# A change to a kernel

A Trainium2 kernel in raw Bass for eight cores. Each change is traced through the code before it is run; then its result is given, and at the end why.

## The inputs

From the reference program:

~~~python
D_MODEL = 1024
BATCH = 2
SEQ = 8192
DEPTH = 1
POOL_WIDTH = D_MODEL // 2
POOL_WINDOWS = (2, 4, 8, 16)
POOL_GROUPS = len(POOL_WINDOWS)
POOL_GROUP_WIDTH = POOL_WIDTH // POOL_GROUPS
HEAD_DIM = 64
N_Q_HEADS = (D_MODEL // 2) // HEAD_DIM
N_KV_HEADS = 2
GQA_GROUP = N_Q_HEADS // N_KV_HEADS
ATTN_WIDTH = N_Q_HEADS * HEAD_DIM
KV_WIDTH = N_KV_HEADS * HEAD_DIM
WINDOW = 128
BLOCK = 128
ROPE_THETA = 10000.0
N_BRANCHES = 2
RMS_EPS = 1e-5
IN_WIDTHS = (POOL_WIDTH, POOL_WIDTH, ATTN_WIDTH, KV_WIDTH, KV_WIDTH, ATTN_WIDTH, N_BRANCHES * D_MODEL)
IN_COLS = int(sum(IN_WIDTHS))
SPLIT_POINTS = [int(v) for v in np.cumsum(IN_WIDTHS)[:-1]]
def setup_inputs(seed: int = 0) -> dict:
    key = jax.random.key(seed)
    ks = jax.random.split(key, 11)
    f32 = jnp.float32
    x = jax.random.normal(ks[0], (BATCH, SEQ, D_MODEL), f32)
    norm_gain = 1.0 + 0.02 * jax.random.normal(ks[1], (DEPTH, D_MODEL), f32)
    w_in = jax.random.normal(ks[2], (DEPTH, D_MODEL, IN_COLS), f32) * D_MODEL ** -0.5
    pool_w = jax.random.normal(ks[3], (DEPTH, POOL_GROUPS, POOL_GROUP_WIDTH, POOL_GROUP_WIDTH), f32) * POOL_GROUP_WIDTH ** -0.5
    pool_scale = 1.0 + 0.1 * jax.random.normal(ks[4], (DEPTH, POOL_WIDTH), f32)
    attn_sinks = 0.5 * jax.random.normal(ks[5], (DEPTH, N_Q_HEADS), f32)
    w_branch_pool = jax.random.normal(ks[6], (DEPTH, POOL_WIDTH, D_MODEL), f32) * POOL_WIDTH ** -0.5
    w_branch_attn = jax.random.normal(ks[7], (DEPTH, ATTN_WIDTH, D_MODEL), f32) * ATTN_WIDTH ** -0.5
    w_out = jax.random.normal(ks[8], (DEPTH, D_MODEL, D_MODEL), f32) * D_MODEL ** -0.5
    final_gain = 1.0 + 0.02 * jax.random.normal(ks[9], (D_MODEL,), f32)
    return {"x": x, "norm_gain": norm_gain, "w_in": w_in, "pool_w": pool_w,
            "pool_scale": pool_scale, "attn_sinks": attn_sinks,
            "w_branch_pool": w_branch_pool, "w_branch_attn": w_branch_attn,
            "w_out": w_out, "final_gain": final_gain}
~~~

## The kernel

This version passes the check below. Parts that the changes do not touch are left out, as marked.

~~~python
import contextlib
import numpy as np
import concourse.bass as bass
import concourse.mybir as mybir
from concourse.bass_utils import run_bass_kernel_spmd
F32 = mybir.dt.float32
BF16 = mybir.dt.bfloat16
AF = mybir.ActivationFunctionType
ALU = mybir.AluOpType
NCORES = 8
D = 1024
SEQ = 8192
T = 2048
W = 512
NS = T // W
NT = 4
IN_COLS = 4352
RMS_EPS = 1e-5
C_K, C_V, C_PU, C_Q, C_Z, C_PZ, C_G0, C_G1 = 0, 128, 256, 768, 1280, 1792, 2304, 3328
CS_GAIN, CS_PSC, CS_SINK, CS_INVC, CS_NEGH, NCST = 0, 8, 12, 20, 84, 85
HALO = -1
class Plan:
    def __init__(self):
        self.steps = []
        self.nth = {}
        self.bank = {}
        self.held = {}
        self.count = {}
        self.free = list(range(8))
        self.holder = {}
    def add(self, *st):
        n = self.count.get(st[0], 0) + 1
        self.count[st[0]] = n
        self.nth[st] = n
        self.steps.append(st)
        return st
    def one(self, *st):
        for b in self.free:
            if b >= 4:
                break
        else:
            b = self.free[0]
        self.free.remove(b)
        self.bank[st] = b
        self.held[st] = [self.holder[b]] if b in self.holder else []
        self.holder[b] = st
        return self.add(*st)
    def two(self, *st):
        best = None
        for p in (0, 2, 4, 6):
            if p in self.free and p + 1 in self.free:
                age = max(self.free.index(p), self.free.index(p + 1)) + (100 if p >= 4 else 0)
                if best is None or age < best[0]:
                    best = (age, p)
        p = best[1]
        self.bank[st] = p
        self.held[st] = []
        for b in (p, p + 1):
            self.free.remove(b)
            if b in self.holder and self.holder[b] not in self.held[st]:
                self.held[st].append(self.holder[b])
            self.holder[b] = st
        return self.add(*st)
    def give(self, st):
        b = self.bank[st]
        self.free.append(b)
        if st[0] in ("S", "PV", "O"):
            self.free.append(b + 1)
def make_plan():
    pl = Plan()
    def chunk(*st):
        pl.give(pl.one(*st))
    def norm_tile(s, t):
        chunk("TR", s, t)
# ... lines 75 to 115 left out
    def a2(s):
        for c in range(4):
            chunk("QK", s, c)
            yield ("pf" if (s == 0 and c == 1) else None)
        yield
        chunk("PU", s, 0)
        pl.add("PF", s, 0)
        yield
    def pz(s, g):
        chunk("PZ", s, g)
        pl.add("PW", s, g)
    def b(s):
# ... lines 128 to 132 left out
        for t in range(NT):
# ... lines 134 to 147 left out
            if t < 3:
                chunk("PU", s, t + 1)
                pfin = t + 1
            yield
            pl.add("PV1", s, t)
            pl.add("FD", s, t)
            pl.give(pv)
            pend = True
            yield
        yield
        chunk("FT", s, 3)
        yield
    def m(s):
        for oc in range(8):
            if oc == 2:
                yield "pf"
            chunk("G0", s, oc)
            yield
            chunk("G1", s, oc)
            yield
            bp = pl.one("BP", s, oc)
            ba = pl.one("BA", s, oc)
            pl.give(bp)
            pl.give(ba)
            yield
    def o(s):
        yield
        for t in range(NT):
            pl.add("LR", s, t)
            y = pl.two("O", s, t)
            pl.add("O0", s, t)
            if t > 0:
                pl.add("OE", s, t - 1)
            yield
            pl.add("O1", s, t)
            pl.give(y)
            yield
        pl.add("OE", s, 3)
        yield
    def chain(*gs):
        for g in gs:
            yield from g
    def drive(gens, ahead=None, on_qfree=None):
        gens = [g if isinstance(g, tuple) else (g, 1) for g in gens]
        while gens:
            for ent in list(gens):
                for _ in range(ent[1]):
                    try:
                        said = next(ent[0])
                    except StopIteration:
                        gens.remove(ent)
                        break
                    if said == "pf" and ahead is not None:
                        next(ahead)
                    if said == "qfree" and on_qfree is not None:
                        gens.append((on_qfree, 1))
    pl.add("SQ", HALO, 0)
    pl.add("CP", HALO, 0)
    norm_tile(HALO, 0)
# ... lines 207 to 221 left out
def build_program():
    nc = bass.Bass("TRN2", target_bir_lowering=False)
    def din(name, shape):
        return nc.dram_tensor(name, list(shape), F32, kind="ExternalInput").ap()
# ... lines 226 to 239 left out
    out_c = nc.dram_tensor("out_c", [T, D], F32, kind="ExternalOutput").ap()
    pl = make_plan()
    nth, held, bankof = pl.nth, pl.held, pl.bank
    es = contextlib.ExitStack()
    def sb(name, shape, dt):
        return es.enter_context(nc.sbuf_tensor("sb_" + name, list(shape), dt))
    sems = {}
    def sem(name):
        if name not in sems:
            sems[name] = es.enter_context(nc.semaphore("s_" + name))
        return sems[name]
    with es:
# ... lines 252 to 257 left out
        cst = sb("cst", [128, NCST], F32)
        fg = sb("fg", [128, D], F32)
# ... lines 260 to 274 left out
        PT = [sb(f"PT{i}", [128, 2, 4, 128], BF16) for i in range(2)]
        go = [sb(f"go{i}", [128, 512], BF16) for i in range(2)]
        goT = [sb(f"goT{i}", [128, 4, W], BF16) for i in range(2)]
        pu = sb("pu", [128, 16 + W], F32)
        pA = sb("pA", [128, 16 + W], F32)
        pB = sb("pB", [128, 16 + W], F32)
        csh, snh = pA[:, 0:128], pB[:, 0:128]
        hist = sb("hist", [128, 4, 16], F32)
        pooled = sb("pooled", [128, W], F32)
        spz = sb("spz", [128, W], F32)
        gpT = [sb(f"gpT{i}", [128, 4, W], BF16) for i in range(2)]
        sg0 = sb("sg0", [128, W], F32)
        sg1 = sb("sg1", [128, W], F32)
        mT = sb("mT", [128, 8, W], BF16)
        ro = [sb(f"ro{i}", [128, D], F32) for i in range(2)]
        st_ss = sb("st_ss", [128, 4], F32)
        st_ms = sb("st_ms", [128, 4], F32)
        st_rs = sb("st_rs", [128, 4], F32)
        den = sb("den", [128, 8], F32)
        rden = sb("rden", [128, 8], F32)
        ps = es.enter_context(nc.psum_tensor("ps", [128, 8 * 512], F32))
        xbuf = [xa[0], xa[1], ro[0], ro[1]]
        def bank(i, n=512):
            return ps[:, i * 512:i * 512 + n]
        def bank_bf(i):
            return ps[:, i * 512:(i + 1) * 512].bitcast(BF16)
        def pair(i):
            return ps[:, i * 512:(i + 2) * 512]
        FREES = {"TR": "dve_hT", "V": "act_v", "QK": "dve_cos", "HP": "dve_hist", "PU": "act_pu",
                 "PZ": "dve_spz", "FA": "act_fold", "FB": "dve_fold", "Z": "dve_sz", "S": "act_exp", "PV": "dve_go", "FT": "act_goT",
                 "G0": "act_g0", "G1": "act_g1", "BP": "dve_bp", "BA": "dve_ba", "O": "dve_res"}
        xslot, xload, xprev = {("LX", HALO, 0): 0}, {("LX", HALO, 0): 1}, {}
        loads, last = [1, 0, 0, 0], [("LX", HALO, 0), None, None, None]
        stores, out_no = [0, 0, 0, 0], {}
        na = 1
        for st in pl.steps:
            if st[0] == "LX":
                if st[1] <= 1:
                    i = (1, 2, 3, 0)[st[2]]
                else:
                    i = na % 2
                    na += 1
            elif st[0] == "LR":
                i = (2, 3, 0, 1)[st[2]] if st[1] >= 2 else 2 + st[2] % 2
            else:
                continue
            if st[0] == "LR":
                stores[i] += 1
                out_no[st] = stores[i]
            loads[i] += 1
            xslot[st], xload[st], xprev[st] = i, loads[i], last[i]
            last[i] = st
        def tile_no(s, t):
            return 0 if s == HALO else 1 + NT * s + t
        def kslot(s, t):
            return tile_no(s, t) % 9
        stat = {}
        for st in pl.steps:
            if st[0] in ("SQ", "O1"):
                stat[st] = len(stat)
        def fresh(seen, name, v):
            if seen.get(name, 0) >= v:
                return False
            seen[name] = v
            return True
        with nc.Block() as block:
            @block.sync
            def _(e):
                e.dma_start(out=xa[0][:, :], in_=x_h[:, :]).then_inc(sem("x0"), 16)
                e.dma_start(out=cst[:, :], in_=cst_d[:, :]).then_inc(sem("cst"), 16)
                e.dma_start(out=qf[:, 0:128], in_=id_d[:, :]).then_inc(sem("id"), 16)
                e.dma_start(out=tf[:, 0:512], in_=msk_d[:, :]).then_inc(sem("msk"), 16)
                e.dma_start(out=csh, in_=cos_d[:, 0:128]).then_inc(sem("csh"), 16)
                e.dma_start(out=snh, in_=sin_d[:, 0:128]).then_inc(sem("snh"), 16)
                for st in pl.steps:
                    k, s = st[0], (st[1] if len(st) > 1 else None)
                    if k in ("LX", "LR"):
                        i, was = xslot[st], xprev[st]
                        if was is not None and was[0] == "LX":
                            e.wait_ge(sem("act_xs"), nth[("CP",) + was[1:]])
                        elif was is not None:
                            e.wait_ge(sem(f"out{i}"), 16 * out_no[was])
                        r0 = s * W + st[2] * 128
                        e.dma_start(out=xbuf[i][:, :], in_=x_c[r0:r0 + 128, :]).then_inc(sem(f"x{i}"), 16)
                    elif k == "LT":
                        if s > 0:
                            e.wait_ge(sem("dve_rope"), nth[("QK", s - 1, 3)])
                        c0 = 128 + s * W
                        e.dma_start(out=cs[:, :], in_=cos_d[:, c0:c0 + W]).then_inc(sem("cs"), 16)
                        e.dma_start(out=sn[:, :], in_=sin_d[:, c0:c0 + W]).then_inc(sem("sn"), 16)
                    elif k == "WLATE":
                        e.dma_start(out=fg[:, :], in_=fg_d[:, :]).then_inc(sem("fg"), 16)
            @block.gpsimd
            def _(e):
                def wload(dst, src, name):
                    e.dma_start(out=dst, in_=src, max_dma_last_dim=4096).then_inc(sem("w_" + name), 16)
                def wcols(c0, n, name):
                    wload(w_in[:, :, c0:c0 + n], w_in_d[:, :, c0:c0 + n], name)
                def rstd(j, name, v):
                    c = j % 4
                    e.wait_ge(sem(name), v)
                    e.tensor_scalar(out=st_ms[:, c:c + 1], in0=st_ss[:, c:c + 1], scalar1=1.0 / D, scalar2=RMS_EPS,
                                    op0=ALU.mult, op1=ALU.add).then_inc(sem("pool_ms"), 1)
                    e.wait_ge(sem("pool_ms"), j + 1)
                    e.tensor_tensor(out=st_rs[:, c:c + 1], in0=st_ms[:, c:c + 1],
                                    in1=cst[:, CS_NEGH:CS_NEGH + 1], op=ALU.pow).then_inc(sem("pool_rstd"), 1)
                adds = 0
                npu = 0
# ... lines 383 to 387 left out
                wcols(C_Z, 512, "z")
                e.wait_ge(sem("cst"), 16)
                for st in pl.steps:
                    k, s = st[0], (st[1] if len(st) > 1 else None)
                    if k == "SQ":
                        rstd(stat[st], "act_ss", nth[st])
                    elif k == "WMID":
# ... lines 395 to 420 left out
                        a, b_, sh, lo = pA, pB, 2, 1
                        while sh < 2 << g:
                            lo2 = lo + sh
                            e.wait_ge(sem("pool_add"), adds)
                            e.tensor_tensor(out=b_[:, lo2:n], in0=a[:, lo2:n], in1=a[:, lo2 - sh:n - sh],
                                            op=ALU.add).then_inc(sem("pool_add"), 1)
                            adds += 1
                            a, b_, sh, lo = b_, a, sh * 2, lo2
                    elif k == "BA":
                        e.wait_ge(sem("dve_bp"), nth[st])
                        e.wait_ge(sem("dve_ba"), nth[st])
                        if s > 0 and st[2] == 0:
                            e.wait_ge(sem("pe_o"), nth[("O1", s - 1, 3)])
                        e.tensor_tensor(out=mT[:, st[2], :], in0=sg0[:, :], in1=sg1[:, :],
                                        op=ALU.add).then_inc(sem("pool_m"), 1)
                    elif k == "O1":
                        rstd(stat[st], "act_so", nth[st])
                    elif k == "OE":
                        i = xslot[("LR",) + st[1:]]
                        r0 = s * W + st[2] * 128
                        e.wait_ge(sem("dve_y"), nth[st])
                        e.dma_start(out=out_c[r0:r0 + 128, :], in_=xbuf[i][:, :]).then_inc(sem(f"out{i}"), 16)
                for i in range(4):
                    e.wait_ge(sem(f"out{i}"), 16 * stores[i])
            @block.tensor
            def _(e):
                seen = {}
                def bank_free(st):
                    for h in held[st]:
                        if fresh(seen, FREES[h[0]], nth[h]):
                            e.wait_ge(sem(FREES[h[0]]), nth[h])
                def fm_chunk(st, c0, wname, n=W):
                    s = st[1]
                    last = 3 if s != HALO else 0
                    if fresh(seen, "dve_hT", nth[("TR", s, last)]):
                        e.wait_ge(sem("dve_hT"), nth[("TR", s, last)])
                    if wname is None:
                        for name in ("act_fold", "dve_fold"):
                            if fresh(seen, name, 4):
# ... lines 460 to 463 left out
                    for kc in range(8):
                        mm = e.matmul(bank(bankof[st], n), lhsT=w_in[:, kc, c0:c0 + 128], rhs=hT[s % 2][:, kc, 0:n],
                                      start=(kc == 0), stop=(kc == 7))
                    return mm
                def tm_chunk(st, c0, n, wname):
                    s, t = st[1], st[2]
                    if fresh(seen, "dve_hT", nth[("TR", s, t)]):
                        e.wait_ge(sem("dve_hT"), nth[("TR", s, t)])
                    if fresh(seen, "w_" + wname, 16):
                        e.wait_ge(sem("w_" + wname), 16)
                    bank_free(st)
                    for kc in range(8):
                        mm = e.matmul(bank(bankof[st], n), lhsT=hT[s % 2][:, kc, t * 128:(t + 1) * 128],
                                      rhs=w_in[:, kc, c0:c0 + n], start=(kc == 0), stop=(kc == 7))
                    return mm
                e.wait_ge(sem("dve_id"), 1)
                for st in pl.steps:
                    k, s = st[0], (st[1] if len(st) > 1 else None)
                    if k == "TR":
# ... lines 483 to 486 left out
                        for kc in range(8):
                            mm = e.transpose(out=tp[:, kc * 128:(kc + 1) * 128], in_=xs[i][:, kc * 128:(kc + 1) * 128],
                                             identity=idb[:, :])
                        mm.then_inc(sem("pe_hT"), 1)
                    elif k == "V":
                        tm_chunk(st, C_V, 128, "kv").then_inc(sem("pe_v"), 1)
# ... lines 493 to 503 left out
                    elif k in ("FA", "FB"):
# ... lines 505 to 509 left out
                        for g in range(4):
                            mm = e.matmul(bank(bankof[st])[:, g * 128:(g + 1) * 128], lhsT=puT[:, g, kc * 128:(kc + 1) * 128],
                                          rhs=pw[:, g, :], start=True, stop=True)
                        mm.then_inc(sem("pe_fa" if k == "FA" else "pe_fb"), 1)
                    elif k == "Z":
                        tm_chunk(st, C_Z, 512, "z").then_inc(sem("pe_z"), 1)
                    elif k == "S":
# ... lines 517 to 521 left out
                        for kb in range(2):
                            sl = (tile_no(s, t) - 1 + kb) % 9
                            mm = e.matmul(bank(bankof[st] + kb).rearrange("p (j q) -> p j q", j=4),
                                          lhsT=kZ[g][:, sl * 128:(sl + 1) * 128], rhs=rq,
                                          start=True, stop=True)
                        mm.then_inc(sem("pe_s"), 1)
                    elif k in ("PV", "PV1"):
                        t = st[2]
# ... lines 530 to 536 left out
                        for j in range(4):
                            for kb in range(2):
                                sl = (tile_no(s, t) - 1 + kb) % 9
                                mm = e.matmul(ps[:, oa * 512 + j * 65:oa * 512 + j * 65 + 65], lhsT=PT[g][:, kb, j, :],
                                              rhs=vA[:, sl, g, :], start=(kb == 0), stop=(kb == 1))
                        mm.then_inc(sem("pe_pv"), 1)
                    elif k == "FT":
                        t = st[2]
# ... lines 545 to 547 left out
                        for c in range(4):
                            mm = e.transpose(out=tp[:, c * 128:(c + 1) * 128], in_=go[t % 2][:, c * 128:(c + 1) * 128],
                                             identity=idb[:, :])
                        mm.then_inc(sem("pe_goT"), 1)
                    elif k == "G0":
                        fm_chunk(st, C_G0 + st[2] * 128, "g0").then_inc(sem("pe_g0"), 1)
                    elif k == "G1":
                        fm_chunk(st, C_G1 + st[2] * 128, "g1").then_inc(sem("pe_g1"), 1)
                    elif k == "BP":
# ... lines 557 to 562 left out
                        for kc in range(4):
                            mm = e.matmul(bank(bankof[st]), lhsT=w_bp[:, kc, oc * 128:(oc + 1) * 128],
                                          rhs=gpT[s % 2][:, kc, :], start=(kc == 0), stop=(kc == 3))
                        mm.then_inc(sem("pe_bp"), 1)
                    elif k == "BA":
                        oc = st[2]
# ... lines 569 to 573 left out
                        for kc in range(4):
                            mm = e.matmul(bank(bankof[st]), lhsT=w_ba[:, kc, oc * 128:(oc + 1) * 128],
                                          rhs=goT[s % 2][:, kc, :], start=(kc == 0), stop=(kc == 3))
                        mm.then_inc(sem("pe_ba"), 1)
                    elif k in ("O0", "O1"):
                        t = st[2]
                        half = 0 if k == "O0" else 1
                        y = bankof[("O", s, t)]
                        if half == 0:
                            if fresh(seen, "w_out", 16):
                                e.wait_ge(sem("w_out"), 16)
                            bank_free(("O", s, t))
                        if t > 0:
                            parts = [(half, kc) for kc in range(8)]
                        elif half == 0:
                            parts = [(h, kc) for h in range(2) for kc in range(7)]
                        else:
                            parts = [(h, 7) for h in range(2)]
                        for h, kc in parts:
                            if fresh(seen, "pool_m", nth[("BA", s, kc)]):
                                e.wait_ge(sem("pool_m"), nth[("BA", s, kc)])
                            mm = e.matmul(bank(y + h), lhsT=mT[:, kc, t * 128:(t + 1) * 128],
                                          rhs=w_out[:, kc, h * 512:(h + 1) * 512], start=(kc == 0), stop=(kc == 7))
                        if half == 1:
                            mm.then_inc(sem("pe_o"), 1)
            @block.scalar
            def _(e):
                e.wait_ge(sem("cst"), 16)
                e.activation(out=esink[:, :], in_=cst[:, CS_SINK:CS_SINK + 8], func=AF.Exp).then_inc(sem("act_esink"), 1)
                for st in pl.steps:
                    k, s = st[0], (st[1] if len(st) > 1 else None)
                    if k == "SQ":
                        x = ("LX",) + st[1:]
                        i = xslot[x]
                        j = stat[st]
                        e.wait_ge(sem(f"x{i}"), 16 * xload[x])
                        if j >= 4:
                            e.wait_ge(sem("pool_rstd"), j - 3)
                        if s in (0, 1) and st[2] >= 2:
                            e.activation(out=PT[st[2] - 2][:, :, :, :].rearrange("p a j q -> p (a j q)"),
                                         in_=xbuf[i][:, :], func=AF.Square,
                                         accum_out=st_ss[:, j % 4:j % 4 + 1]).then_inc(sem("act_ss"), 1)
                        else:
                            n = tile_no(s, st[2])
                            if n >= 2:
                                e.wait_ge(sem("pe_hT"), n - 1)
                            e.activation(out=xs[n % 2][:, :], in_=xbuf[i][:, :], func=AF.Square,
                                         accum_out=st_ss[:, j % 4:j % 4 + 1]).then_inc(sem("act_ss"), 1)
                    elif k == "CP":
                        x = ("LX",) + st[1:]
                        n = tile_no(s, st[2])
                        j = stat[("SQ",) + st[1:]]
                        e.wait_ge(sem("pool_rstd"), j + 1)
                        if n >= 2:
                            e.wait_ge(sem("pe_hT"), n - 1)
                        e.activation(out=xs[n % 2][:, :], in_=xbuf[xslot[x]][:, :], func=AF.Copy,
                                     scale=st_rs[:, j % 4:j % 4 + 1]).then_inc(sem("act_xs"), 1)
                    elif k == "V":
                        e.wait_ge(sem("pe_v"), nth[st])
                        if s == HALO:
                            e.wait_ge(sem("pool_ones"), 1)
                        e.activation(out=vA[:, kslot(s, st[2]), :, 0:64],
                                     in_=bank(bankof[st], 128).rearrange("p (g d) -> p g d", g=2),
                                     func=AF.Copy).then_inc(sem("act_v"), 1)
                    elif k == "FA":
                        e.wait_ge(sem("pe_fa"), nth[st])
                        e.activation(out=w_in[:, st[2], C_PU:C_PU + 512], in_=bank(bankof[st]),
                                     func=AF.Copy).then_inc(sem("act_fold"), 1)
                    elif k == "PU":
                        e.wait_ge(sem("pe_pu"), nth[st])
                        if nth[st] > 1:
                            e.wait_ge(sem("dve_pooled"), nth[st] - 1)
                        e.activation(out=pu[:, 16:16 + W], in_=bank(bankof[st]), func=AF.Copy).then_inc(sem("act_pu"), 1)
                    elif k == "PZ":
                        e.wait_ge(sem("pe_pz"), nth[st])
                        if nth[st] > 1:
                            e.wait_ge(sem("dve_gp"), nth[st] - 1)
                        e.activation(out=spz[:, :], in_=bank(bankof[st]), func=AF.Tanh, scale=0.5).then_inc(sem("act_spz"), 1)
                    elif k == "Z":
                        e.wait_ge(sem("pe_z"), nth[st])
                        if nth[st] > 1:
                            e.wait_ge(sem("dve_go"), nth[st] - 1)
                        e.activation(out=sz[:, :], in_=bank(bankof[st]), func=AF.Tanh, scale=0.5).then_inc(sem("act_sz"), 1)
                    elif k == "S":
                        g = st[3]
                        e.wait_ge(sem("pe_s"), nth[st])
                        e.activation(out=PT[g][:, :, :, :].rearrange("p a j q -> p (a j q)"), in_=pair(bankof[st]),
                                     func=AF.Exp, scale=0.125).then_inc(sem("act_exp"), 1)
                    elif k == "FT":
                        t = st[2]
                        e.wait_ge(sem("pe_goT"), nth[st])
                        e.activation(out=goT[s % 2][:, :, t * 128:(t + 1) * 128],
                                     in_=bank_bf(bankof[st])[:, 0:512].rearrange("p (c q) -> p c q", c=4),
                                     func=AF.Copy, scale=0.5).then_inc(sem("act_goT"), 1)
                    elif k == "G0":
                        e.wait_ge(sem("pe_g0"), nth[st])
                        if nth[st] > 1:
                            e.wait_ge(sem("pool_m"), nth[st] - 1)
                        if s > 0 and st[2] == 0:
                            e.wait_ge(sem("act_so"), NT * s)
                        e.activation(out=sg0[:, :], in_=bank(bankof[st]), func=AF.Tanh, scale=0.5).then_inc(sem("act_g0"), 1)
                    elif k == "G1":
                        e.wait_ge(sem("pe_g1"), nth[st])
                        if nth[st] > 1:
                            e.wait_ge(sem("pool_m"), nth[st] - 1)
                        e.activation(out=sg1[:, :], in_=bank(bankof[st]), func=AF.Tanh, scale=0.5).then_inc(sem("act_g1"), 1)
                    elif k == "O1":
                        i = xslot[("LR",) + st[1:]]
                        j = stat[st]
                        e.wait_ge(sem("dve_res"), nth[st])
                        e.wait_ge(sem("pool_rstd"), j - 3)
                        if nth[st] > 1:
                            e.wait_ge(sem("act_so"), nth[st] - 1)
                        e.activation(out=sg0[:, :].bitcast(BF16), in_=xbuf[i][:, :], func=AF.Square,
                                     accum_out=st_ss[:, j % 4:j % 4 + 1]).then_inc(sem("act_so"), 1)
            @block.vector
            def _(e):
                seen = {}
                for g in range(2):
                    e.memset(kZ[g][:, :], 0.0).then_inc(sem("dve_zero"), 1)
                e.wait_ge(sem("id"), 16)
                e.tensor_copy(out=idb[:, :], in_=qf[:, 0:128]).then_inc(sem("dve_id"), 1)
                e.wait_ge(sem("msk"), 16)
                e.tensor_copy(out=msk[:, :], in_=tf[:, 0:512]).then_inc(sem("dve_id"), 1)
                e.wait_ge(sem("cst"), 16)
                e.tensor_scalar(out=psc[:, :], in0=cst[:, CS_PSC:CS_PSC + 4], scalar1=0.5, scalar2=None,
                                op0=ALU.mult).then_inc(sem("dve_psc"), 1)
                e.wait_ge(sem("act_esink"), 1)
                gain_b = cst[:, CS_GAIN:CS_GAIN + 8].unsqueeze(2).to_broadcast([128, 8, 128])
                for st in pl.steps:
                    k, s = st[0], (st[1] if len(st) > 1 else None)
                    if k == "TR":
                        t = st[2]
                        e.wait_ge(sem("pe_hT"), nth[st])
                        if s >= 2 and t == 0:
                            e.wait_ge(sem("pe_g1"), nth[("G1", s - 2, 7)])
                        if s == 1 and t == 0:
                            e.wait_ge(sem("pe_hp"), 4)
                        e.tensor_tensor(out=hT[s % 2][:, :, t * 128:(t + 1) * 128],
                                        in0=bank_bf(bankof[st]).rearrange("p (k t) -> p k t", k=8), in1=gain_b,
                                        op=ALU.mult).then_inc(sem("dve_hT"), 1)
                    elif k == "QK":
                        n = 128 if s == HALO else W
# ... lines 717 to 730 left out
                        e.tensor_tensor(out=tf[0:64, 0:n], in0=src[64:128, :], in1=s_[64:128, 0:n],
                                        op=ALU.mult).then_inc(sem("dve_sin"), 1)
                        e.tensor_tensor(out=tf[64:128, 0:n], in0=src[0:64, :], in1=s_[0:64, 0:n],
                                        op=ALU.mult).then_inc(sem("dve_sin"), 1)
                        e.tensor_tensor(out=qf[:, 0:n], in0=src, in1=c_[:, 0:n],
                                        op=ALU.mult).then_inc(sem("dve_cos"), 1)
                        if st[2] != 4 and s > 0:
                            e.wait_ge(sem("pe_s"), nth[("S", s - 1, 3, 1)])
# ... lines 739 to 751 left out
                    elif k == "FB":
                        e.wait_ge(sem("pe_fb"), nth[st])
                        e.tensor_copy(out=w_in[:, st[2], C_PU:C_PU + 512],
                                      in_=bank(bankof[st])).then_inc(sem("dve_fold"), 1)
                    elif k == "HP":
                        e.wait_ge(sem("pe_hp"), nth[st])
                        e.tensor_copy(out=hist[:, st[2], :],
                                      in_=bank(bankof[st], 128)[:, 112:128]).then_inc(sem("dve_hist"), 1)
                    elif k == "PF":
                        g = st[2]
# ... lines 762 to 771 left out
                        else:
                            op.then_inc(sem("dve_edge"), 1)
                            ic = cst[:, CS_INVC + g * 16:CS_INVC + (g + 1) * 16]
                            e.tensor_tensor(out=oth[:, 0:16], in0=cur[:, 16:32], in1=ic,
                                            op=ALU.mult).then_inc(sem("dve_edge"), 1)
                            e.wait_ge(sem("dve_edge"), 2 * g + 2)
                            e.tensor_tensor(out=pooled[:, 0:16], in0=oth[:, 0:16], in1=pu[:, 16:32],
                                            op=ALU.subtract).then_inc(sem("dve_pooled"), 1)
                    elif k == "PZ":
                        e.wait_ge(sem("act_spz"), nth[st])
                        e.scalar_tensor_tensor(out=spz[:, :], in0=spz[:, :], scalar=1.0, in1=bank(bankof[st]),
                                               op0=ALU.add, op1=ALU.mult).then_inc(sem("dve_spz"), 1)
                    elif k == "PW":
                        g = st[2]
# ... lines 786 to 791 left out
                        e.scalar_tensor_tensor(out=gpT[s % 2][:, g, :], in0=pooled[:, :], scalar=psc[:, g:g + 1],
                                               in1=spz[:, :], op0=ALU.mult, op1=ALU.mult).then_inc(sem("dve_gp"), 1)
                    elif k == "Z":
                        e.wait_ge(sem("act_sz"), nth[st])
                        e.scalar_tensor_tensor(out=sz[:, :], in0=sz[:, :], scalar=1.0, in1=bank(bankof[st]),
                                               op0=ALU.add, op1=ALU.mult).then_inc(sem("dve_sz"), 1)
                    elif k == "S":
                        t, g = st[2], st[3]
# ... lines 800 to 803 left out
                        e.tensor_tensor(out=PT[g][:, :, :, :], in0=PT[g][:, :, :, :], in1=mk,
                                        op=ALU.mult).then_inc(sem("dve_mask"), 1)
                    elif k == "FD":
                        t = st[2]
                        oa = bankof[("PV", s, t, 0)]
                        O = pair(oa).rearrange("p (g c) -> p g c", g=2)[:, :, 0:260].rearrange("p g (j e) -> p g j e", e=65)
# ... lines 810 to 818 left out
                        z4 = sz[:, :].rearrange("p (g j d) -> p g j d", g=2, j=4)
                        e.tensor_tensor(out=z4, in0=z4, in1=rb, op=ALU.mult).then_inc(sem("dve_szr"), 1)
                        e.wait_ge(sem("dve_szr"), nth[st])
                        if nth[st] > 2:
                            e.wait_ge(sem("pe_goT"), nth[st] - 2)
                        e.tensor_tensor(out=go[t % 2][:, :].rearrange("p (g j d) -> p g j d", g=2, j=4),
                                        in0=O[:, :, :, 0:64], in1=z4, op=ALU.mult).then_inc(sem("dve_go"), 1)
                    elif k == "BA":
                        oc = st[2]
                        e.wait_ge(sem("pe_bp"), nth[st])
                        e.wait_ge(sem("act_g0"), nth[st])
                        e.scalar_tensor_tensor(out=sg0[:, :], in0=sg0[:, :], scalar=1.0, in1=bank(bankof[("BP", s, oc)]),
                                               op0=ALU.add, op1=ALU.mult).then_inc(sem("dve_bp"), 1)
                        e.wait_ge(sem("pe_ba"), nth[st])
                        e.wait_ge(sem("act_g1"), nth[st])
                        e.scalar_tensor_tensor(out=sg1[:, :], in0=sg1[:, :], scalar=1.0, in1=bank(bankof[st]),
                                               op0=ALU.add, op1=ALU.mult).then_inc(sem("dve_ba"), 1)
                    elif k == "O1":
                        x = ("LR",) + st[1:]
                        i = xslot[x]
                        e.wait_ge(sem("pe_o"), nth[st])
                        e.wait_ge(sem(f"x{i}"), 16 * xload[x])
                        e.scalar_tensor_tensor(out=xbuf[i][:, :], in0=pair(bankof[("O",) + st[1:]]), scalar=0.5,
                                               in1=xbuf[i][:, :], op0=ALU.mult,
                                               op1=ALU.add).then_inc(sem("dve_res"), 1)
                    elif k == "OE":
                        i = xslot[("LR",) + st[1:]]
                        j = stat[("O1",) + st[1:]]
                        if fresh(seen, "fg", 16):
                            e.wait_ge(sem("fg"), 16)
                        e.wait_ge(sem("pool_rstd"), j + 1)
                        e.scalar_tensor_tensor(out=xbuf[i][:, :], in0=xbuf[i][:, :], scalar=st_rs[:, j % 4:j % 4 + 1],
                                               in1=fg[:, :], op0=ALU.mult, op1=ALU.mult).then_inc(sem("dve_y"), 1)
    return nc
def _host_layout(x, norm_gain, w_in, pool_w, pool_scale, attn_sinks, w_branch_pool, w_branch_attn, w_out, final_gain):
    f32 = np.float32
    halves = lambda a, b: np.concatenate([h * 64 + d + np.arange(32) for d in (0, 32) for h in (a, b)])
    perm = np.concatenate([
        1536 + halves(0, 1), 1664 + np.arange(128), np.arange(512),
        np.concatenate([1024 + halves(c, 4 + c) for c in range(4)]),
        1792 + np.arange(512), 512 + np.arange(512), 2304 + np.arange(2048)])
    kmaj = lambda w, kc: np.ascontiguousarray(w.reshape(kc, 128, w.shape[1]).transpose(1, 0, 2))
    shared = {
        "w_in_l": kmaj(np.asarray(w_in[0], f32)[:, perm], 8),
        "w_puT_l": np.ascontiguousarray(np.asarray(w_in[0], f32)[:, 0:512].reshape(D, 4, 128).transpose(2, 1, 0)),
        "w_bp_l": kmaj(np.asarray(w_branch_pool[0], f32), 4),
        "w_ba_l": kmaj(np.asarray(w_branch_attn[0], f32), 4),
# ... lines 866 to 876 left out
    for c in range(NCORES):
# ... lines 878 to 885 left out
        m["cosT"] = np.ascontiguousarray(np.tile(cosr, (4, 1)))
        m["sinT"] = np.ascontiguousarray(np.concatenate([sinr, sinr, -sinr, -sinr], axis=0))
        m["masks"] = np.ascontiguousarray(np.concatenate([mp, mc, mp if p0 > 0 else np.zeros_like(mp), mc], axis=1))
        cst = np.zeros((128, NCST), f32)
# ... lines 890 to 900 left out
_NC_CACHE = {}
def kernel(x, norm_gain, w_in, pool_w, pool_scale, attn_sinks, w_branch_pool, w_branch_attn, w_out, final_gain):
    maps = _host_layout(x, norm_gain, w_in, pool_w, pool_scale, attn_sinks, w_branch_pool, w_branch_attn, w_out,
                        final_gain)
    if "nc" not in _NC_CACHE:
        _NC_CACHE["nc"] = build_program()
    res = run_bass_kernel_spmd(_NC_CACHE["nc"], maps, core_ids=list(range(NCORES)))
    out = np.empty((2, SEQ, D), np.float32)
    for c in range(NCORES):
        b, j = divmod(c, 4)
        out[b, j * T:(j + 1) * T] = res.results[c]["out_c"]
    return out
~~~

## The check

Each version is built for the chip and then run in the instruction-level simulator with its race detector on. The run must end, and the outputs must be finite and agree with the reference within bounds. A version can fail by a data race, a semaphore race, a deadlock, NaN or inf, wrong values, a read of memory that it has not written, or a refusal by the build. The simulator fills memory that was never written with NaN and refuses most reads of bytes that still belong to an earlier tile. The race detector takes semaphore waits and drains, with what follows from them, as order. Queue order serves between TensorE's matmuls and transposes, except in the row-tile case below; on another engine it does not order a compute instruction's write after an earlier compute instruction's read, whatever the distance. It also counts as data races, when nothing orders them, two engines on one PSUM bank and 32-partition quadrant, reads included; two matmuls from different row tiles of one tiling mode into one bank and quadrant; and two Pool instructions in which different Q7 cores both read or both write the same 16 partitions, the cores being counted from each operand's start partition. A wait on an engine's compute instruction covers its earlier compute instructions. Most reads of SBUF or PSUM bytes last written under another tensor's name are refused, padding included.

## Change 1, to the kernel above

~~~diff
--- before.py
+++ after.py
@@ -19,6 +19,7 @@
 C_K, C_V, C_PU, C_Q, C_Z, C_PZ, C_G0, C_G1 = 0, 128, 256, 768, 1280, 1792, 2304, 3328
 CS_GAIN, CS_PSC, CS_SINK, CS_INVC, CS_NEGH, NCST = 0, 8, 12, 20, 84, 85
 HALO = -1
+LAST = (NS - 1, NT - 1)
 class Plan:
     def __init__(self):
         self.steps = []
@@ -174,6 +175,7 @@
         yield
         for t in range(NT):
             pl.add("LR", s, t)
+        for t in range(NT):
             y = pl.two("O", s, t)
             pl.add("O0", s, t)
             if t > 0:
@@ -290,6 +292,7 @@
         st_ss = sb("st_ss", [128, 4], F32)
         st_ms = sb("st_ms", [128, 4], F32)
         st_rs = sb("st_rs", [128, 4], F32)
+        st_half = sb("st_half", [128, 1], F32)
         den = sb("den", [128, 8], F32)
         rden = sb("rden", [128, 8], F32)
         ps = es.enter_context(nc.psum_tensor("ps", [128, 8 * 512], F32))
@@ -319,7 +322,7 @@
             else:
                 continue
             if st[0] == "LR":
-                stores[i] += 1
+                stores[i] += 2 if st[1:] == LAST else 1
                 out_no[st] = stores[i]
             loads[i] += 1
             xslot[st], xload[st], xprev[st] = i, loads[i], last[i]
@@ -364,6 +367,19 @@
                         e.dma_start(out=sn[:, :], in_=sin_d[:, c0:c0 + W]).then_inc(sem("sn"), 16)
                     elif k == "WLATE":
                         e.dma_start(out=fg[:, :], in_=fg_d[:, :]).then_inc(sem("fg"), 16)
+                    elif k == "OE":
+                        i = xslot[("LR",) + st[1:]]
+                        r0 = s * W + st[2] * 128
+                        if st[1:] == LAST:
+                            e.wait_ge(sem("dve_y0"), 1)
+                            e.dma_start(out=out_c[r0:r0 + 128, 0:512], in_=xbuf[i][:, 0:512]).then_inc(sem(f"out{i}"), 16)
+                            e.wait_ge(sem("dve_y"), nth[st])
+                            e.dma_start(out=out_c[r0:r0 + 128, 512:], in_=xbuf[i][:, 512:]).then_inc(sem(f"out{i}"), 16)
+                        else:
+                            e.wait_ge(sem("dve_y"), nth[st])
+                            e.dma_start(out=out_c[r0:r0 + 128, :], in_=xbuf[i][:, :]).then_inc(sem(f"out{i}"), 16)
+                for i in range(4):
+                    e.wait_ge(sem(f"out{i}"), 16 * stores[i])
             @block.gpsimd
             def _(e):
                 def wload(dst, src, name):
@@ -433,15 +449,18 @@
                             e.wait_ge(sem("pe_o"), nth[("O1", s - 1, 3)])
                         e.tensor_tensor(out=mT[:, st[2], :], in0=sg0[:, :], in1=sg1[:, :],
                                         op=ALU.add).then_inc(sem("pool_m"), 1)
+                    elif k == "O1" and st[1:] == LAST:
+                        j = stat[st]
+                        c = j % 4
+                        e.wait_ge(sem("act_so0"), 1)
+                        e.wait_ge(sem("act_so"), nth[st])
+                        e.tensor_scalar(out=st_ms[:, c:c + 1], in0=st_ss[:, c:c + 1], scalar1=st_half[:, :],
+                                        scalar2=RMS_EPS, op0=ALU.add, op1=ALU.add).then_inc(sem("pool_ms"), 1)
+                        e.wait_ge(sem("pool_ms"), j + 1)
+                        e.tensor_tensor(out=st_rs[:, c:c + 1], in0=st_ms[:, c:c + 1],
+                                        in1=cst[:, CS_NEGH:CS_NEGH + 1], op=ALU.pow).then_inc(sem("pool_rstd"), 1)
                     elif k == "O1":
                         rstd(stat[st], "act_so", nth[st])
-                    elif k == "OE":
-                        i = xslot[("LR",) + st[1:]]
-                        r0 = s * W + st[2] * 128
-                        e.wait_ge(sem("dve_y"), nth[st])
-                        e.dma_start(out=out_c[r0:r0 + 128, :], in_=xbuf[i][:, :]).then_inc(sem(f"out{i}"), 16)
-                for i in range(4):
-                    e.wait_ge(sem(f"out{i}"), 16 * stores[i])
             @block.tensor
             def _(e):
                 seen = {}
@@ -596,6 +615,8 @@
                                           rhs=w_out[:, kc, h * 512:(h + 1) * 512], start=(kc == 0), stop=(kc == 7))
                         if half == 1:
                             mm.then_inc(sem("pe_o"), 1)
+                        elif (s, t) == LAST:
+                            mm.then_inc(sem("pe_o0"), 1)
             @block.scalar
             def _(e):
                 e.wait_ge(sem("cst"), 16)
@@ -680,12 +701,20 @@
                     elif k == "O1":
                         i = xslot[("LR",) + st[1:]]
                         j = stat[st]
-                        e.wait_ge(sem("dve_res"), nth[st])
                         e.wait_ge(sem("pool_rstd"), j - 3)
                         if nth[st] > 1:
                             e.wait_ge(sem("act_so"), nth[st] - 1)
-                        e.activation(out=sg0[:, :].bitcast(BF16), in_=xbuf[i][:, :], func=AF.Square,
-                                     accum_out=st_ss[:, j % 4:j % 4 + 1]).then_inc(sem("act_so"), 1)
+                        if st[1:] == LAST:
+                            e.wait_ge(sem("dve_res0"), 1)
+                            e.activation(out=sg0[:, 0:256].bitcast(BF16), in_=xbuf[i][:, 0:512], func=AF.Square,
+                                         scale=D ** -0.5, accum_out=st_ss[:, j % 4:j % 4 + 1]).then_inc(sem("act_so0"), 1)
+                        e.wait_ge(sem("dve_res"), nth[st])
+                        if st[1:] == LAST:
+                            e.activation(out=sg0[:, 256:512].bitcast(BF16), in_=xbuf[i][:, 512:], func=AF.Square,
+                                         scale=D ** -0.5, accum_out=st_half[:, :]).then_inc(sem("act_so"), 1)
+                        else:
+                            e.activation(out=sg0[:, :].bitcast(BF16), in_=xbuf[i][:, :], func=AF.Square,
+                                         accum_out=st_ss[:, j % 4:j % 4 + 1]).then_inc(sem("act_so"), 1)
             @block.vector
             def _(e):
                 seen = {}
@@ -836,8 +865,17 @@
                     elif k == "O1":
                         x = ("LR",) + st[1:]
                         i = xslot[x]
+                        e.wait_ge(sem(f"x{i}"), 16 * xload[x])
+                        if st[1:] == LAST:
+                            y = bankof[("O",) + st[1:]]
+                            e.wait_ge(sem("pe_o0"), 1)
+                            e.scalar_tensor_tensor(out=xbuf[i][:, 0:512], in0=bank(y), scalar=0.5, in1=xbuf[i][:, 0:512],
+                                                   op0=ALU.mult, op1=ALU.add).then_inc(sem("dve_res0"), 1)
+                            e.wait_ge(sem("pe_o"), nth[st])
+                            e.scalar_tensor_tensor(out=xbuf[i][:, 512:], in0=bank(y + 1), scalar=0.5, in1=xbuf[i][:, 512:],
+                                                   op0=ALU.mult, op1=ALU.add).then_inc(sem("dve_res"), 1)
+                            continue
                         e.wait_ge(sem("pe_o"), nth[st])
-                        e.wait_ge(sem(f"x{i}"), 16 * xload[x])
                         e.scalar_tensor_tensor(out=xbuf[i][:, :], in0=pair(bankof[("O",) + st[1:]]), scalar=0.5,
                                                in1=xbuf[i][:, :], op0=ALU.mult,
                                                op1=ALU.add).then_inc(sem("dve_res"), 1)
@@ -847,6 +885,14 @@
                         if fresh(seen, "fg", 16):
                             e.wait_ge(sem("fg"), 16)
                         e.wait_ge(sem("pool_rstd"), j + 1)
+                        if st[1:] == LAST:
+                            e.scalar_tensor_tensor(out=xbuf[i][:, 0:512], in0=xbuf[i][:, 0:512],
+                                                   scalar=st_rs[:, j % 4:j % 4 + 1], in1=fg[:, 0:512],
+                                                   op0=ALU.mult, op1=ALU.mult).then_inc(sem("dve_y0"), 1)
+                            e.scalar_tensor_tensor(out=xbuf[i][:, 512:], in0=xbuf[i][:, 512:],
+                                                   scalar=st_rs[:, j % 4:j % 4 + 1], in1=fg[:, 512:],
+                                                   op0=ALU.mult, op1=ALU.mult).then_inc(sem("dve_y"), 1)
+                            continue
                         e.scalar_tensor_tensor(out=xbuf[i][:, :], in0=xbuf[i][:, :], scalar=st_rs[:, j % 4:j % 4 + 1],
                                                in1=fg[:, :], op0=ALU.mult, op1=ALU.mult).then_inc(sem("dve_y"), 1)
     return nc
~~~

### Trace

1. The diff, in its order.
- `LAST = (NS - 1, NT - 1)` = (3, 3), defined after `NS` and `NT`.
- `o(s)`: the four `pl.add("LR", s, t)` move into their own loop, ahead of the loop with `O`, `O0`, `OE`, `O1`.
- A new SBUF tensor `st_half` [128, 1] fp32.
- `stores[i]` counts 2 for `LAST`.
- Sync queue: new `OE` branch issuing the stores to `out_c` (two halves for `LAST`), then the final waits on `out0..out3`.
- Pool queue: `OE` branch and final waits removed; a special `O1` for `LAST`, with `act_so0`, `act_so`, `pool_ms`, `pool_rstd`.
- TensorE: `pe_o0` on the last matmul of `O0` for `LAST`.
- ScalarE `O1`: the `dve_res` wait moves down; `LAST` squares two halves, into `st_ss` and `st_half`.
- VectorE `O1` and `OE`: the `x{i}` wait moves up; `LAST` is split into halves with `dve_res0`, `dve_y0`.

2. New operands: are they legal? `sg0[:, 0:256].bitcast(BF16)` gives 512 bf16 columns, matching `xbuf[i][:, 0:512]`; `sg0[:, 256:512]` likewise. `scalar1=st_half[:, :]` is one fp32 value per partition in SBUF, on Pool, with no PSUM operand. VectorE's `bank(y)` is its one PSUM input, and the output goes to SBUF. `st_half` costs 4 bytes a partition. Nothing printed here gives the build a reason to refuse.

3. The split statistic. The `Square` with `scale=D ** -0.5` sums x²/1024 over each half, so `st_ss + st_half + RMS_EPS` equals the old mean plus epsilon. Is `st_half` written before its read? Its writer increments `act_so`, and Pool waits `act_so` >= `nth[st]` as well as `act_so0` >= 1. Both halves are covered. The `st_ss` column is reused only after `pool_rstd` >= j - 3, and that wait still stands ahead of both writes.

4. The halves on PSUM and `xbuf`. For t = 3, `O0` runs `parts = [(0, kc) ...]`, all in bank y, and `pe_o0` rides on its last matmul. VectorE then reads bank y while TensorE writes bank y + 1. The Trainium skill's PSUM page counts a collision by bank and quadrant, so two different banks do not meet. ScalarE reads `xbuf` columns 0:512 after `dve_res0`, while VectorE writes 512:1024: disjoint bytes. In `OE`, the `pool_rstd` wait follows `act_so0` and `act_so`, hence `dve_res0` and `dve_res`, so the in-place rewrite is ordered after both halves were written and squared.

5. Moved waits. VectorE `O1` waits `x{i}` and then `pe_o`; both still come before the operation. ScalarE `O1` still waits `dve_res` before reading the full `xbuf` for an ordinary tile. Neither order changes what is guarded.

6. Stores for `LAST`: the slot is `(2, 3, 0, 1)[3]` = 1. `LR(2, 3)` makes `stores[1]` 1 and `LR(3, 3)` makes it 3, so the final wait is 48. One store for (2, 3) and two halves for (3, 3) give 3 × 16 = 48. The count agrees.

7. Now the sync queue with its two kinds of steps, `LR` and `OE`. Slots for s = 0 come from `2 + st[2] % 2`: `LR(0,0)` → 2, `LR(0,1)` → 3, `LR(0,2)` → 2, `LR(0,3)` → 3. The new loop in `o(s)` holds no `yield`:
`for t in range(NT): pl.add("LR", s, t)`
So the four entries stand next to each other in `pl.steps`, whatever `drive` interleaves around them. No `LX` can fall between them.

8. Hence `last[2]` is `LR(0,0)` when `LR(0,2)` is met, and `xprev[LR(0,2)] = LR(0,0)`. `stores` is raised only for `LR` steps, so for the first window `out_no[LR(0,0)]` is 1. On sync, `LR(0,2)` takes the branch
`e.wait_ge(sem(f"out{i}"), 16 * out_no[was])`
which is `out2` >= 16.

9. Who raises `out2` to 16? The only increments of `out{i}` are the stores under `OE`. The removed Pool branch was the only other place, and the diff moves it whole into the sync loop. `OE(0,0)` is added by `pl.add("OE", s, t - 1)` at t = 1, after the `LR` loop. On sync it is therefore issued after `LR(0,2)`.

10. Could the store for `LR(0,0)` be reached another way? Sync runs `for st in pl.steps` in one stream, and `wait_ge` holds that stream. While sync stands at `out2` >= 16, it cannot come to the `OE(0,0)` that would raise it. The value of `out2` is 0, since no earlier `LR` or store uses slot 2's semaphore. If the left-out plan ran another window of s < 2 first, the same pattern would arise there: `LR(1,2)` would wait on the store of `LR(1,0)`, again later on sync.

11. Before the change the same wait would have been met. Pool issued `OE`, on another queue, and in the old `o(s)` `LR(0,2)` was added in the t = 2 trip, after `OE(0,0)` had been added in the t = 1 trip. Either alteration matters; together they put waiter and raiser on one queue in the wrong order.

12. For s >= 2 the slots are 2, 3, 0, 1, all distinct, so a window does not wait on its own stores. That is no help, because sync never gets past s = 0. The order of later `LX` steps against `OE` lies in lines left out, and nothing depends on it.

13. What do the others do? `LR(0,0)` and `LR(0,1)` are loaded, so tiles 0 and 1 can be projected, normed and their `OE` computed by VectorE, raising `dve_y` to 2. For tile 2, VectorE `O1` waits on `x2` for a load never issued. VectorE stops, and ScalarE and TensorE follow on its semaphores, Pool on ScalarE's `act_so`. Sync waits on itself.

14. Weighing. The halves of the last tile check out in ordering, arithmetic and counts, but are never executed. The fault in steps 8 to 10 does not depend on timing: `LR(0,2)` waits for a store standing behind it on the same queue. No new unordered access is executed before that point, since everything ahead of it is ordinary tiles with the old waits. The forecast is a deadlock in the first window's output phase, on every schedule.

Verdict before the run: it deadlocks (chance of passing: 2 in 100).

### Result

The version deadlocked.

~~~text
DeadlockException: Deadlock detected!
simulate(): machine quiescent with 5 timeline(s) still parked — deadlock:
  Core 0: SP waits for an instruction of its own.
  Core 0: SP is stuck at I-86 (EventSemaphore, just before kernel.py:361): s_out2 (Sem114) is 0 and must be >= 16. SP I-91 (DMACopy, kernel.py:380) would add 16, but comes 5 instructions after this wait, on the same engine; 5 more instructions would add to it.
  Core 0: ACT is stuck at I-3580 (EventSemaphore, just before kernel.py:716): s_dve_res (Sem177) is 2 and must be >= 3. DVE I-4382 (TensorScalarPtr, kernel.py:879) would add 1, but comes 2 instructions after I-4380, where DVE is stuck; 13 more instructions would add to it.
  Core 0: DVE is stuck at I-4380 (EventSemaphore, just before kernel.py:879): s_x2 (Sem107) is 48 and must be >= 64. SP I-87 (DMACopy, kernel.py:361) would add 16, but comes 1 instruction after I-86, where SP is stuck; 4 more instructions would add to it.
  Core 0: PL is stuck at I-340 (EventSemaphore, just before kernel.py:392): s_act_so (Sem145) is 2 and must be >= 3. ACT I-3581 (Activation, kernel.py:716) would add 1, but comes 1 instruction after I-3580, where ACT is stuck; 13 more instructions would add to it.
  Core 0: PE is stuck at I-1800 (EventSemaphore, just before kernel.py:484): s_dve_cos (Sem153) is 12 and must be >= 13. DVE I-4387 (TensorTensor, kernel.py:764) would add 1, but comes 7 instructions after I-4380, where DVE is stuck; 8 more instructions would add to it.
~~~

## Trying a fix

Steps 8 to 10 found it: SP I-86 is the wait of `LR(0,2)` for `s_out2` >= 16, and I-91 is the store of `OE(0,0)`, five instructions behind. The same slip exists for `LR(0,3)`, `LR(1,2)` and `LR(1,3)`. Each must follow its slot's store.

~~~diff
--- before.py
+++ after.py
@@ -174,5 +174,5 @@
     def o(s):
         yield
-        for t in range(NT):
+        for t in range(2 if s < 2 else NT):
             pl.add("LR", s, t)
         for t in range(NT):
@@ -181,4 +181,6 @@
             if t > 0:
                 pl.add("OE", s, t - 1)
+                if s < 2 and t + 1 < NT:
+                    pl.add("LR", s, t + 1)
             yield
             pl.add("O1", s, t)
~~~

For s < 2 two loads run ahead, and `LR(s,t+1)` follows `OE(s,t-1)`, which stores its slot; it still precedes `O1(s,t+1)`. Every tile keeps one load, and the store counts stay. From s = 2 the four slots differ. The risk is an `LX` of window 3 lying in left-out lines between `LR(2,2)` and its store; window 2's `QK` already running beside `O1(0,2)` makes that unlikely. The last tile's halves run for the first time. Chance of passing: 88 in 100.

The patched version passed the check.

The pass confirms that with `LR(s,t+1)` behind `OE(s,t-1)` on sync, loads and stores complete, and the last tile's halves pass too; no chip ran it. The patch cures the fault. It gives up part of the change: for s < 2 only two loads run ahead. The forecast's `LX` risk was a guess at left-out lines; no such block occurred. The half-tile split was not tested alone.

## Why change 1 failed

A queue that stands at a wait never reaches the increment behind it, so each load must stand behind the store that frees its slot when one queue issues both. The rule comes from the code, where `e.wait_ge(sem(f"out{i}"), 16 * out_no[was])` holds sync, and from the message. Before the change two things protected these lines: Pool issued the stores, and `LR(0,2)` came after `OE(0,0)` in the plan. A chip would hang too, since the cycle lies in one instruction stream (not run).

The trace in hindsight. The forecast was right, and steps 8 to 10 decided it.

Step 7's "two kinds of steps" leaves out `LX`, `LT` and `WLATE`, which sync also issues; the fault does not turn on them. Step 11 is wrong at "Either alteration matters" if that means that one is enough. With the stores left on Pool, the grouped loads only make sync wait for Pool, and `OE(0,0)` needs `LR(0,0)`, already issued. With the old `o(s)`, `OE(0,0)` precedes `LR(0,2)` on sync too. Only the two together close the cycle in the first window (neither was run alone).

Steps 10 and 12 leave part of the plan open. The message settles that the first wait on `out2` blocks, and the patched version's pass shows that the left-out order of `LX` against the stores does not block sync either. The failing run never reached the half-tile split of steps 3 to 6. The patched version keeps it unchanged and passes with it, which agrees with those steps.

To carry over. Whenever one queue issues both the loads and the stores of reused slots, list for each load the store its slot waits for and check that this store stands earlier on that queue.
